# A change to a kernel

A Trainium2 kernel in raw Bass. Each change is traced through the code before it is run; then its result is given, and at the end why.

## The inputs

From the reference program:

~~~python
D_MODEL = 1024
BATCH = 1
SEQ = 256
DEPTH = 1
MEM_TOKENS = 256
EPS = 1e-6
MLA_HEADS = 8
MLA_NOPE = 64
MLA_ROPE = 32
MLA_V = 64
MLA_Q_RANK = 256
MLA_KV_RANK = 128
ROPE_BASE = 10000.0
Q_BLOCK = 128
HY_WIDTH = D_MODEL - MLA_HEADS * MLA_V
HY_ORDER = 2
HY_DIRS = 2
HY_BANDS = 16
HY_EMB = 1 + 2 * HY_BANDS
HY_FFN = 64
HY_TARGET = 1e-2
HY_FAST_PCT = 0.3
HY_SLOW_PCT = 1.5
OFF_Q = 0
OFF_KV = OFF_Q + MLA_Q_RANK
OFF_KR = OFF_KV + MLA_KV_RANK
OFF_HY = OFF_KR + MLA_ROPE
IN_COLS = OFF_HY + 3 * HY_WIDTH
MEM_HEADS = 4
MEM_HEAD_DIM = D_MODEL // MEM_HEADS
N_GROUPS = 4
EXPERTS_PER_GROUP = 8
TOP_K_IN_GROUP = 2
D_EXPERT = 256
D_MIX = D_MODEL
D_LRU = D_MIX // 2
D_ATTN = D_MIX - D_LRU
N_LRU_BLOCKS = 8
LRU_BLOCK = D_LRU // N_LRU_BLOCKS
CONV_WIDTH = 4
LRU_C = 8.0
N_HEADS = 8
HEAD_DIM = D_ATTN // N_HEADS
MOBA_BLOCK = 256
MOBA_TOPK = 3
Q_CHUNK = 32
REL_BUCKETS = 32
REL_MAX_DIST = 128
N_EXPERTS = N_GROUPS * EXPERTS_PER_GROUP
EXPERT_TOPK = 2
MOE_ROWS = 128
N_MOD = 6
def setup_inputs(seed=0):
    out = dict(first_inputs(seed))
    for name, value in second_inputs(seed + 1).items():
        if name != "x":
            out[name + "_2"] = value
    return out
def setup_inputs(seed=0):
    import zlib
    import numpy as np
    out = dict(_drawn_inputs(seed))
    spreads = {}
    factors = {'q_norm_g': 2.975,
     'hy_freq': 5.737,
     'attn_out_g': 3.166,
     'hy_out_g': 2.954,
     'cross_norm_g': 8.0,
     'mem_norm_g': 5.685,
     'ffn_norm_g': 3.702,
     'b_route_group': 7.656,
     'b_route_expert': 4.25,
     'final_norm_g': 20.798,
     'b_ada_2': 3.617,
     'conv_b_2': 8.0,
     'w_gate_a_2': 3.259,
     'b_gate_a_2': 64.0,
     'b_gate_x_2': 23.312,
     'rel_bias_2': 2.814,
     'norm_lru_g_2': 94.589,
     'norm_attn_g_2': 79.118,
     'ln1_b_2': 2.69,
     'b_router_group_2': 38.42,
     'b_router_expert_2': 60.756,
     'ln2_b_2': 2.76}
    for name, (base, spread) in spreads.items():
        noise = np.random.default_rng([zlib.crc32(name.encode()), seed]).standard_normal(out[name].shape)
        drawn = base * np.exp(spread * noise) if base else spread * noise
        out[name] = __import__('jax').numpy.asarray(drawn.astype(out[name].dtype))
    for name, factor in factors.items():
        out[name] = (out[name] * factor).astype(out[name].dtype)
    return out
~~~

## The kernel

This version passes the check below. Parts that the changes do not touch are left out, as marked.

~~~python
import itertools
from contextlib import ExitStack
import concourse.bass as bass
import numpy as np
from concourse import mybir
F32 = mybir.dt.float32
F32R = mybir.dt.float32r
I32 = mybir.dt.int32
ALU = mybir.AluOpType
ACT = mybir.ActivationFunctionType
AXX = mybir.AxisListType.X
P = 128
S = 256
D = 1024
KD = D // P
TT = S // P
H1, NOPE, ROPE, VD = 8, 64, 32, 64
# ... lines 18 to 22 left out
XH, XHD = 4, 256
G, EPG = 4, 8
NE = G * EPG
FE = 256
NPAIR = 2 * S
WIN = {1: 32, 2: 64}
PAD = 64
SORTED = NPAIR + PAD
NX = {b: NPAIR // w for b, w in WIN.items()}
XSTART, XEXPERT, XRANK, XCOUNT = {1: NE, 2: NE - 1}, {1: NE + 16, 2: 2 * NE - 1}, {1: NE + 40, 2: 2 * NE + 7}, {1: NE + 32, 2: 2 * NE + 15}
XORDER, TURNED = NE, 8
RING = 4
# ... lines 35 to 38 left out
BUCKETS, MAX_DIST = 32, 128
# ... lines 40 to 63 left out
def _tables():
# ... lines 65 to 74 left out
    put("iota", np.tile(np.arange(NPAIR), (P, 1)))
# ... lines 76 to 90 left out
    scale = (NOPE + ROPE) ** -0.5
# ... lines 92 to 123 left out
    onehot = np.zeros((P, 2 * S), f)
    onehot[bucket, np.arange(2 * S)] = 1
    return t, dft, filt, feat, onehot
UNITS = [("filt", 2048 + 2048 + 512 + 64 + 256 + 64 + 64), ("lat", KD * LAT), ("hy0", KD * HW), ("hy1", KD * HW), ("hy2", KD * HW),
# ... lines 128 to 137 left out
FEAT = S + 2 * FFN
# ... lines 139 to 154 left out
EXPERT = {1: (6, 7, 5, 0), 2: (4, 5, 6, 7)}
# ... lines 156 to 164 stand in the diff
           ("ga", 2, (5, 6)), ("gx", 2, (7, 0)), ("ak", 2, (1, 2)), ("g1r", 2, (3, 4))]
# ... lines 166 to 189 left out
ADA_SETS = {_i: _s for _s in ((0, 7), (7, 9), (9, 10), (10, 12)) for _i in range(*_s)}
# ... lines 191 to 204 left out
NORMS = [(_t, 2) for _t in ("xn_x", "xn_m", "ao_n", "z_n", "xn_c", "xn_r1", "xn_u", "xn_r2")]
def upto(order, tag, t=None):
    n = 0
    for name, w in order:
        if name == tag:
            return n + (w if t is None else t + 1)
        n += w
    raise KeyError(tag)
def two_blocks(nc, A, out):
    ctx = ExitStack()
    with ctx:
# ... lines 216 to 218 left out
        def sem(name):
            if name not in made:
                made[name] = ctx.enter_context(nc.semaphore(name))
            return made[name]
        tab = sb("tab", [P, NTAB])
        col = sb("col", [P, NCOL])
        X = sb("X", [P, TT, D])
        ROW = sb("ROW", [P, TT * D])
# ... lines 227 to 244 left out
        bias_rows = nc.dram_tensor("bias_rows", (H1, 2 * S), F32, kind="Internal").ap()
        def three(ap, a):
            return ap.rearrange("p (a b) -> p a b", a=a)
        HT = three(HTf[:, :], KD)
        XN = three(XNf[:, :], TT)
        def T(name, rows=P):
            return tab[0:rows, TAB_AT[name]:TAB_AT[name] + dict(TABS)[name]]
        def C(name, k=0, w=1, rows=P):
            return col[0:rows, COL_AT[name] + k:COL_AT[name] + k + w]
        ident, ones, stack = T("ident"), T("ones"), T("stack")
# ... lines 255 to 259 left out
        def area(at, n):
            assert at + n <= AR
            return arena[:, at:at + n]
# ... lines 263 to 295 left out
        xsT, behind = three(area(0, KD * SORTED), KD), three(area(KD * SORTED + NPAIR + 2048, 2048), 4)
        at = 2 * KD * SORTED
        gu_sb = area(at, 512)
        expert_at = at
        def expert_tiles(b):
            w = WIN[b]
            return (w, area(expert_at + 512, 4 * w), area(expert_at + 768, 2 * w), three(area(expert_at + 3328, 2 * w), 2),
                    area(expert_at + 2048, 2 * KD * w).rearrange("p (i k w) -> p i k w", i=2, k=KD))
# ... lines 304 to 307 left out
        sel = three(area(at + 3584, 1024), TT)
        y_high, y_low, y_gated = area(at + 1024, 512), area(at + 1536, 512), area(KD * SORTED + NPAIR, 512)
        onto = {1: three(area(at + 2560, 512), 2), 2: three(area(KD * SORTED, 512), 2)}
        listed, listed_x = [area(at + 3072 + 64 * q, 64).rearrange("p (e c) -> p e c", c=2) for q in range(2)]
# ... lines 312 to 325 stand in the diff
            assert route_at + used["route"] <= AR
# ... lines 327 to 339 left out
        def take(pe, stage, j=0):
            b, use = place(stage, j)
            assert use == taken[b], (stage, j, taken)
            taken[b] += 1
            if use:
                pe.wait_ge(sem(f"bank_free{b}"), use)
            return bank[b]
        def full(last, stage, j=0):
            last.then_inc(sem(f"bank_full{place(stage, j)[0]}"), 1)
        def got(eng, stage, j=0):
            b, use = place(stage, j)
            eng.wait_ge(sem(f"bank_full{b}"), use + 1)
            return bank[b]
        def free(last, stage, j=0):
            last.then_inc(sem(f"bank_free{place(stage, j)[0]}"), 1)
        def ready(eng, stage, j=0):
            b, use = place(stage, j)
            eng.wait_ge(sem(f"bank_free{b}"), use + 1)
        def expert_banks(b):
            return [bank[i] for i in EXPERT[b]]
# ... lines 360 to 383 left out
        def R(ap):
            return bass.AP(rounded[ap.tensor.name], ap.offset, ap.ap)
# ... lines 386 to 432 left out
        gmx, gex, gsum, pgrp = route(2), three(route(8), TT), route(2), route(2)
# ... lines 434 to 436 left out
        m1, m2, i1, i2, ex2 = [route(2) for _ in range(5)]
        w_both = route(4)
        w1, w2 = w_both[:, 0:2], w_both[:, 2:4]
# ... lines 440 to 445 left out
        counts, starts, nx, xincl, xex = [route(32) for _ in range(5)]
# ... lines 447 to 458 stand in the diff
        block = ctx.enter_context(nc.Block())
        W_MOE = [A["experts"], A["experts_2"]]
        @block.sync
        def _(sp):
# ... lines 463 to 465 left out
            def experts(b):
                base = MOE_AT[b]
                w = W_MOE[b]
                if b == 0:
                    sp.wait_ge(sem("skip_z"), TT * ORDER)
                    for j in range(2):
# ... lines 472 to 483 stand in the diff
                                 ).then_inc(sem(f"outside{n % 2}"), 16)
# ... lines 485 to 490 stand in the diff
                    filled("cnt2")
                    beside_ring(2, 1)
# ... lines 493 to 507 stand in the diff
                    return w[bass.ds(e, 1)].rearrange("a p f -> p (a f)")
                for e in range(RING + ways, first):
# ... lines 510 to 542 left out
            at = dict(UNITS)["filt"] - FEAT
# ... lines 544 to 572 left out
        def _(pe):
            mm, tr = nc.tensor.matmul, nc.tensor.transpose
            def occupy(stage, j, n, w=ident, x=T("iota")[:, 0:256]):
                b, use = place(stage, j)
                if use:
                    pe.wait_ge(sem(f"bank_free{b}"), use)
                for _ in range(n):
                    mm(bank[b][:, 0:256], w, x, start=True, stop=True)
# ... lines 581 to 583 left out
                    pe.wait_ge(sem("normed"), upto(NORMS, ready_sem, t))
# ... lines 585 to 818 left out
                        pe.wait_ge(sem("normed"), upto(NORMS, "ao_n" if j < 2 else "z_n", t))
# ... lines 820 to 870 left out
            def moe(b):
# ... lines 872 to 884 left out
                full(last, f"rt{b}")
# ... lines 886 to 892 stand in the diff
                if b == 2:
                    pe.wait_ge(sem("diag2"), 2)
                def start_sum(js):
                    for j in js:
                        acc[j] = take(pe, f"sct{b}", j)
# ... lines 898 to 904 stand in the diff
                    mm(out, T("tri"), M12, start=True, stop=False)
# ... lines 906 to 916 left out
# ... lines 917 to 954 stand in the diff
                    if b == 2:
                        for k in range(KD):
                            for g in range(2):
                                last = mm(gu_bank[g * wide:(g + 1) * wide, 0:256], xw[:, k, :],
                                          w[k // 4][:, k % 4, g * 256:(g + 1) * 256], start=k == 0, stop=k == KD - 1)
# ... lines 960 to 966 stand in the diff
                    for c in range(4 if b == 1 else 2):
                        last = tr(guT_bank[:, c * P:(c + 1) * P], gu_sb[:, c * P:(c + 1) * P], ident)
                    return last
# ... lines 970 to 1002 left out
                ways = 3 - b
# ... lines 1004 to 1007 left out
                def beside_ring(e):
                    return e - RING + 2 * (b - 1) if isinstance(e, int) and RING <= e < RING + ways else None
                def gate_arrived(e, r):
                    n = beside_ring(e)
                    if n is not None:
                        pe.wait_ge(sem(f"outside{n % 2}"), 48 * b)
                        return outside[n][0]
                    q = rung(e, r)
                    i = base + r - ways * in_turn(e)
                    pe.wait_ge(sem(f"slot_full{slot(base + q)}"), (e - r) * (16 // RING) + 16 * (i // RING + 1))
                    return halves(ring[:, slot(base + q), :])
# ... lines 1019 to 1027 left out
                def step(e, r, first=()):
                    if 1 not in first:
# ... lines 1030 to 1032 left out
                        gu_T().then_inc(sem(f"guT_done{b}"), 1)
# ... lines 1034 to 1051 stand in the diff
                        gu_T().then_inc(sem(f"guT_done{b}"), 1)
# ... lines 1053 to 1056 left out
                        down(down_arrived(e - 1, (r - 1) % RING)).then_inc(sem(f"down_done{b}"), 1)
# ... lines 1058 to 1063 stand in the diff
                    for r in range(RING):
# ... lines 1065 to 1069 left out
                pe.wait_ge(sem(f"hb{b}"), last_step + 1)
                down(down_arrived(last_step, last_step % RING), hb_x[b], list_bank).then_inc(sem(f"down_done{b}"), 1)
                pe.wait_ge(sem(f"y_low{b}"), last_step)
                to_tokens(0).then_inc(sem(f"to_tokens{b}"), 1)
                with pe.If(n > 0):
# ... lines 1075 to 1089 stand in the diff
                        to_tokens(0).then_inc(sem(f"to_tokens{b}"), 1)
# ... lines 1091 to 1213 left out
        def _(act):
            A_ = nc.scalar.activation
            steps = [0]
            def link(ins):
                steps[0] += 1
                ins.then_inc(sem("act_step"), 1)
                act.wait_ge(sem("act_step"), steps[0])
# ... lines 1221 to 1454 left out
                half_squares("mo", 0, t, ssq_r)
# ... lines 1456 to 1486 stand in the diff
                def gate_silu():
# ... lines 1488 to 1490 left out
                def silu(e):
                    act.wait_ge(sem("gsum1" if b == 1 else "guT_done2"), e + 1)
                    gate_silu().then_inc(sem(f"silu{b}"), 1)
                def evac_gu(e, first=False):
                    act.wait_ge(sem(f"gu_done{b}"), e + 1)
# ... lines 1496 to 1509 left out
                for e in range(RING):
# ... lines 1511 to 1532 stand in the diff
                act.wait_ge(sem("routed"), 2 * b - 1)
# ... lines 1534 to 1536 left out
                if b == 1:
                    act.wait_ge(sem("cur1"), NE)
                    act.wait_ge(sem("down_done1"), NE)
                    A_(R(y_last), list_bank[:, :], ACT.Copy, scale=cur[:, 1, 1:2]).then_inc(sem("y_high1"), 1)
                if b == 2:
                    act.wait_ge(sem("y_gated2"), NE)
# ... lines 1543 to 1551 stand in the diff
                        else:
# ... lines 1553 to 1570 left out
            act.wait_ge(sem("bias_out"), 16)
# ... lines 1572 to 1612 left out
            A_(th[:, :, :], th[:, :, :], ACT.Sqrt).then_inc(sem("mult"), 1)
# ... lines 1614 to 1702 left out
        def _(dve):
# ... lines 1704 to 1706 left out
            def link(ins):
                steps[0] += 1
                ins.then_inc(sem("dve_step"), 1)
                dve.wait_ge(sem("dve_step"), steps[0])
# ... lines 1711 to 1717 left out
                    V.tensor_scalar(dst(t), src(t), rstd[:, t:t + 1], None, ALU.mult).then_inc(sem("normed"), 1)
# ... lines 1719 to 1997 left out
                    V.tensor_scalar(XN[:, t, :], X[:, t, :], rstd[:, t:t + 1], None, ALU.mult).then_inc(sem("normed"), 1)
# ... lines 1999 to 2051 left out
            def window(e, i, table=0, top=NPAIR):
                return dve.value_load(tabi[0:1, bass.ds(table + e, 1)] if not isinstance(e, int)
                                      else tabi[0:1, table + e:table + e + 1], min_val=0, max_val=top)
            def moe(b):
                if b == 1:
                    scaled("r", dev_r, rstd_r, "xn_r1")
                    gain, shift = (lambda k: C("ffn_norm_g", k)), None
# ... lines 2059 to 2071 stand in the diff
                lg = three(ps[:, 0:128], TT)[:, :, 0:G + NE]
# ... lines 2073 to 2103 left out
                free(of_tokens(got(dve, f"cnt{b}")), f"cnt{b}")
# ... lines 2105 to 2136 stand in the diff
                    if k == KD - 1:
                        sorted_part(k, ps, slice(0, WIN[b])).then_inc(sem("pad"), 1)
                    free(sorted_part(k, ps, slice(WIN[b] if k == KD - 1 else 0, NPAIR)), f"gx{b}", k)
                if b == 2:
                    sorted_out(1)
                rank_of_slot(b, iota[:, 0:WIN[b]]).then_inc(sem("lists"), 1)
                if b == 1:
                    ready(dve, "adac8")
                    ready(dve, "adac9")
# ... lines 2146 to 2166 stand in the diff
                def to_slots(e, i, first=False, lists=listed, column=None):
# ... lines 2168 to 2189 left out
                gu_bank, guT_bank, d_bank, list_bank = expert_banks(b)
                def gate_sum():
                    return V.reduce_sum(three(gu_sum, 4),
                                        guT_bank[:, :].rearrange("p (c g w) -> p c w g", c=4, g=P // wide), AXX)
# ... lines 2194 to 2199 left out
                        dve.wait_ge(sem("guT_done1"), e + 1)
                        gate_sum().then_inc(sem("gsum1"), 1)
# ... lines 2202 to 2206 left out
                c1, s1, x1, xi1, xe1 = counts[r, :], starts[r, :], nx[r, :], xincl[r, :], xex[r, :]
# ... lines 2208 to 2212 left out
                shift, moved = XNf[0:1, 1600:1600 + NE - TURNED], XNf[0:1, 1632:1632 + NE - 1 - TURNED]
# ... lines 2214 to 2221 left out
                    V.tensor_copy(tabi[0:1, XORDER + TURNED - 1:XORDER + TURNED], T("iota")[r, TURNED - 1:TURNED])
# ... lines 2223 to 2256 left out
                    link(V.tensor_tensor(mk, mk, each(T("iota")[r, 0:NE]), ALU.mult))
# ... lines 2258 to 2295 left out
                last_step = NE - 1
                xi = 0
# ... lines 2298 to 2316 left out
                else:
# ... lines 2318 to 2327 left out
                    dve.wait_ge(sem("bias_out"), 16)
                    dve.wait_ge(sem("y_high1"), NE)
                    V.scalar_tensor_tensor(out=R(y_last_low), in0=list_bank[:, :], scalar=cur[:, 1, 1:2], in1=R(y_last),
                                           op0=ALU.mult, op1=ALU.subtract).then_inc(sem("y_low1"), 1)
                dve.wait_ge(sem(f"gu_done{b}"), last_step + 1)
                with dve.If(extras > 0):
                    with dve.Fori(0, extras) as j:
# ... lines 2335 to 2349 stand in the diff
                                      ).then_inc(sem(f"cur{b}"), 1)
                        dve.wait_ge(sem(f"cur{b}"), j * 3 + (last_step + 4))
                        dve.wait_ge(sem(f"to_tokens{b}"), j + last_step)
# ... lines 2353 to 2355 left out
                        if b == 2:
                            dve.wait_ge(sem("extra_down2"), j + 2)
                            gated(xi).then_inc(sem("extra_d2"), 1)
# ... lines 2359 to 2361 left out
            def gained(j, total=None):
# ... lines 2363 to 2365 left out
                cols = slice((j % 2) * 512, (j % 2 + 1) * 512)
# ... lines 2367 to 2382 left out
                V.tensor_scalar(XN[:, t, :], X[:, t, :], mean, rstd_n[0][:, t:t + 1], sub, ALU.mult).then_inc(sem("normed"), 1)
# ... lines 2384 to 2448 left out
            dve.wait_ge(sem("mult"), 1)
# ... lines 2450 to 2588 left out
                                ).then_inc(sem("normed"), 1)
# ... lines 2590 to 2592 left out
            def last_norm(t, mean, sub):
# ... lines 2594 to 2599 left out
                for u in range(2):
                    cols = slice(u * 512, (u + 1) * 512)
# ... lines 2602 to 2614 left out
        def _(pool):
            G_ = nc.gpsimd
            steps = [0]
            def link(ins):
                steps[0] += 1
                ins.then_inc(sem("pool_step"), 1)
                pool.wait_ge(sem("pool_step"), steps[0])
# ... lines 2622 to 2655 left out
                    pool.wait_ge(sem("skip_z"), TT * n + t + 1)
# ... lines 2657 to 2663 stand in the diff
            pool.wait_ge(sem("mask_row"), 1)
# ... lines 2665 to 2667 left out
            pool.dma_start(ROW[:, 0:1024], A["gates_w"]).then_inc(sem("gates_w"), 16)
# ... lines 2669 to 2692 left out
def _arrays(i):
    t, dft, filt, feat, onehot = _tables()
# ... lines 2695 to 2698 left out
    cols = []
# ... lines 2700 to 2751 left out
~~~

## The check

Each version is built for the chip and then run in the instruction-level simulator with its race detector on. The run must end, and the outputs must be finite and agree with the reference within bounds. A version can fail by a data race, a semaphore race, a deadlock, NaN or inf, wrong values, a read of memory that it has not written, or a refusal by the build. The simulator fills memory that was never written with NaN and refuses most reads of bytes that still belong to an earlier tile. The race detector takes semaphore waits and drains, with what follows from them, as order. Queue order serves between TensorE's matmuls and transposes, except in the row-tile case below; on another engine it does not order a compute instruction's write after an earlier compute instruction's read, whatever the distance. It also counts as data races, when nothing orders them, two engines on one PSUM bank and 32-partition quadrant, reads included; two matmuls from different row tiles of one tiling mode into one bank and quadrant; and two Pool instructions in which different Q7 cores both read or both write the same 16 partitions, the cores being counted from each operand's start partition. A wait on an engine's compute instruction covers its earlier compute instructions. Most reads of SBUF or PSUM bytes last written under another tensor's name are refused, padding included.

## Change 1, to the kernel above

~~~diff
--- before.py
+++ after.py
@@ -156,9 +156,8 @@
 def _moe_stages(b):
     one = b == 1
     return [(f"rT{b}", 4, ((5, 6, 1, 0), (7, 4, 5, 6))[b - 1])] + [(f"rt{b}", 1, ((2,), (4,))[b - 1]), (f"rl{b}", 1, ((3,), (5,))[b - 1])] \
-        + ([("cnt1", 1, (7,)), ("cns1", 1, (0,)), ("sct1", 4, (1, 2, 3, 4))] if one else [("sct2", 4, (0, 1, 2, 3)), ("cnt2", 1, (6,)), ("cns2", 1, (7,))]) \
-        + [(f"gx{b}", 8, ((5, 6, 7, 0, 5, 6, 7, 0), (4, 5, 6, 7, 4, 5, 6, 7))[b - 1])] \
-        + ([("slots1", 1, (0,)), ("bias", 1, (5,))] if one else [("slots2", 1, (5,))])
+        + ([("bias", 1, (5,)), ("cnt1", 1, (0,)), ("cns1", 1, (7,)), ("sct1", 4, (1, 2, 3, 4)), ("slots1", 1, (7,))] if one else
+           [("sct2", 4, (0, 1, 2, 3)), ("cnt2", 1, (6,)), ("cns2", 1, (7,)), ("gx2", 8, (4, 5, 6, 7, 4, 5, 6, 7)), ("slots2", 1, (5,))])
 STAGES += _moe_stages(1)
 STAGES += [("ada10", 1, (1,))]
 STAGES += [("uT", 4, (3, 4, 5, 6)), ("xl", 2, (7, 0)), ("adac11", 1, (2,)), ("aq", 2, (3, 4)),
@@ -312,14 +311,16 @@
         hb_x = {b: three(area(at + 3456, 2 * w), 2) for b, w in WIN.items()}
         y_last, y_last_low = area(at + 5632, 512), area(at + 6144, 512)
         turn_x, cur = area(at + 3200, 64), three(area(at + 3296, 4), 2)
-        ranked = {b: area(at + 4608, 512).rearrange("p (q g s) -> p q g s", q=4, s=w) for b, w in WIN.items()}
-        pairs = area(at + 5120, 256).rearrange("p (q e c) -> p q e c", q=4, c=2)
-        alpha = area(at + 5376, P)
+        ranked = {b: area(o, 512).rearrange("p (q g s) -> p q g s", q=4, s=WIN[b]) for b, o in ((1, at + 4672), (2, at + 4608))}
+        sorted_at, picked = three(area(at + 3584, TT * (NPAIR + WIN[1])), TT), area(8704, 128).rearrange("p (i t w) -> p i t w", i=2, t=TT)
+        rows_sb = area(8192, 512)
+        pairs = area(at + 5184, 256).rearrange("p (q e c) -> p q e c", q=4, c=2)
+        alpha = area(at + 5440, P)
         xn_high = three(area(KD * SORTED + NPAIR, 2048), TT)
         xn_low = three(area(KD * SORTED + NPAIR + 2048, 2048), TT)
         diag2 = three(HTf[:, 0:1024], KD)
         oneh, relb, brow = area(at + 5632, 512), area(at + 5504, H1), area(at + 6144, 512)
-        turned = area(0, S)
+        turned = {1: area(8832, S), 2: area(0, S)}
         route_at = at + 6656
         def route(n):
             used["route"] += n
@@ -447,12 +448,11 @@
         g2half = route(512)
         pos_both = route(4)
         pos1, pos2 = pos_both[:, 0:2], pos_both[:, 2:4]
-        mk8, tm8, mk8b = [{1: three(x1, NX[1]), 2: three(XNf[:, 512 * q:512 * q + NX[2] * NE], NX[2])}
-                          for q, x1 in enumerate((area(KD * SORTED, 512), area(at + 3584, 512), area(at + 4096, 512)))]
+        mk8, tm8, mk8b = [{1: three(area(4096 + 512 * q, 512), NX[1]),
+                           2: three(XNf[:, 512 * q:512 * q + NX[2] * NE], NX[2])} for q in range(3)]
         xst, xid, xrk = [{1: area(at + 5632 + q, 16), 2: XNf[:, 1536 + q:1552 + q]} for q in (0, 16, 32)]
-        by_tile = three(area(KD * SORTED + NPAIR, 4096), 4)
-        outside = (((three(XNf[:, :], 4), three(HTf[:, :], 4)), ROW[:, :]),
-                   ((by_tile[:, :, 0:512], by_tile[:, :, 512:1024]), X[:, :, :].rearrange("p t d -> p (t d)")),
+        outside = (((three(area(4096, 2048), 4), three(area(6144, 2048), 4)), ROW[:, :]),
+                   ((three(area(0, 2048), 4), three(area(2048, 2048), 4)), HTf[:, :]),
                    ((three(HTf[:, :], 4), X[:, :, :].rearrange("p t (q c) -> p (t q) c", q=2)),
                     xn_low.rearrange("p t d -> p (t d)")))
         prod4, rank4 = route(128).rearrange("p (k t e) -> p k t e", k=2, t=TT), route(4)
@@ -472,12 +472,12 @@
                         k, use = place("mixT", j)
                         sp.wait_ge(sem(f"bank_full{k}"), use + 1)
                     sp.dma_start(outside[0][1], w[RING, :, GU:SLOT]).then_inc(sem("outside0"), 16)
-                for e in range(RING):
+                first = 3 * RING
+                ways = 2 - b
+                def in_ring(e):
                     load(base + e, w[e, :, 0:GU], GU)
                     sp.dma_start(ring[:, slot(base + e), GU:SLOT], w[e, :, GU:SLOT]
                                  ).then_inc(sem(f"slot_down{e}"), 16)
-                first = 3 * RING
-                ways = 2 - b
                 def beside_ring(n, q):
                     e = RING + n % 2
                     sp.dma_start(outside[n][0][q], three(w[e, :, q * GU // 2:(q + 1) * GU // 2], 4)
@@ -485,6 +485,12 @@
                 def filled(stage, j=0):
                     k, use = place(stage, j)
                     sp.wait_ge(sem(f"bank_full{k}"), use + 1)
+                for e in range(RING):
+                    if b == 0 and e == 2:
+                        filled(f"xv{XH - 1}")
+                        for q in range(2):
+                            beside_ring(0, q)
+                    in_ring(e)
                 if b == 1:
                     filled("rt2")
                     beside_ring(2, 0)
@@ -493,15 +499,10 @@
                     filled("gx2", KD - 1)
                     sp.dma_start(outside[2][1], w[RING, :, GU:SLOT]).then_inc(sem("outside0"), 16)
                 else:
-                    sp.wait_ge(sem("xn_low"), TT)
+                    for q in range(2):
+                        beside_ring(1, q)
                     filled("rt1")
-                    for q in range(2):
-                        beside_ring(0, q)
-                    filled("cns1")
                     sp.dma_start(outside[1][1], w[RING + 1, :, GU:SLOT]).then_inc(sem("outside1"), 16)
-                    for q in range(2):
-                        filled("gx1", 4 * q + 3)
-                        beside_ring(1, q)
                 def in_order(at_):
                     e = sp.value_load(tabi[0:1, bass.ds(at_, 1)] if not isinstance(at_, int) else tabi[0:1, at_:at_ + 1],
                                       min_val=0, max_val=NE - 1)
@@ -886,7 +887,7 @@
                 ps = take(pe, f"rl{b}")
                 ready(pe, f"rt{b}")
                 for t in range(TT):
-                    last = mm(ps[:, t * 64:t * 64 + G + NE], turned[:, t * P:(t + 1) * P], stack[:, 0:G + NE],
+                    last = mm(ps[:, t * 64:t * 64 + G + NE], turned[b][:, t * P:(t + 1) * P], stack[:, 0:G + NE],
                               start=True, stop=True)
                 full(last, f"rl{b}")
                 acc = {}
@@ -898,7 +899,12 @@
                         mm(acc[j][:, :], ident if b == 1 else alpha, X[:, j // 2, (j % 2) * 512:(j % 2 + 1) * 512],
                            start=True, stop=False)
                 start_sum(range(3 if b == 1 else 4))
-                occupy(f"cnt{b}", 0, 2)
+                if b == 1:
+                    pe.wait_ge(sem("onehot"), 32)
+                    pe.wait_ge(sem("mask_row"), 1)
+                    ps = take(pe, "bias")
+                    full(mm(ps[0:H1, :], relb[0:BUCKETS + 1, :], oneh[0:BUCKETS + 1, :], start=True, stop=True), "bias")
+                occupy(f"cnt{b}", 0, b)
                 pe.wait_ge(sem("hot"), 2 * b - 1)
                 ps = take(pe, f"cnt{b}")
                 def token_places(out, more):
@@ -917,38 +923,54 @@
                 for t in range(TT):
                     last = mm(ps[:, 2 * NE:4 * NE], ones, hits[:, t, 0:2 * NE], start=t == 0, stop=t == TT - 1)
                 full(last, f"cns{b}")
-                occupy(f"gx{b}", 0, 1 if b == 1 else 2)
+                if b == 2:
+                    occupy("gx2", 0, 2)
                 def gather(k, t):
                     for i, x in enumerate((xn_high, xn_low)):
                         last = mm(gx[k][:, :], R(x[:, t, k * P:(k + 1) * P]), R(sel[:, t, :]),
                                   start=t + i == 0, stop=t + i == TT)
                     if t:
                         full(last, f"gx{b}", k)
-                gx = [take(pe, f"gx{b}", k) for k in range(3)]
-                for t in range(TT):
-                    pe.wait_ge(sem(f"sel{b}"), t + 1)
-                    pe.wait_ge(sem("xn_low"), TT * (b - 1) + t + 1)
-                    for k in range(3):
-                        gather(k, t)
-                for k in range(3, KD):
-                    gx.append(take(pe, f"gx{b}", k))
+                def gather_all():
                     for t in range(TT):
-                        gather(k, t)
-                for k in range(KD - 1):
-                    ready(pe, f"gx{b}", k)
-                pe.wait_ge(sem("pad"), 3 * b)
+                        pe.wait_ge(sem("sel2"), t + 1)
+                        pe.wait_ge(sem("xn_low"), t + 1)
+                        for k in range(3):
+                            gather(k, t)
+                    for k in range(3, KD):
+                        gx.append(take(pe, "gx2", k))
+                        for t in range(TT):
+                            gather(k, t)
+                    for k in range(KD - 1):
+                        ready(pe, "gx2", k)
+                    pe.wait_ge(sem("pad"), 5)
+                if b == 2:
+                    gx = [take(pe, "gx2", k) for k in range(3)]
+                    gather_all()
                 def beside_first():
                     pe.wait_ge(sem("lists"), b)
                     ps = take(pe, f"slots{b}")
                     full(slot_lists(b, ps), f"slots{b}")
-                    if b == 1:
-                        pe.wait_ge(sem("onehot"), 32)
-                        pe.wait_ge(sem("mask_row"), 1)
-                        ps = take(pe, "bias")
-                        full(mm(ps[0:H1, :], relb[0:BUCKETS + 1, :], oneh[0:BUCKETS + 1, :], start=True, stop=True), "bias")
                 gu_bank, guT_bank, d_bank, list_bank = expert_banks(b)
                 wide, gu_sum, sg, hb, xwin = expert_tiles(b)
                 sides = P // wide
+                def token_rows(i):
+                    for h in range(2):
+                        for t in range(TT):
+                            g = wide * (2 * h + t)
+                            last = mm(list_bank[g:g + wide, :], picked[:, i, t, :], XN[:, t, h * 512:(h + 1) * 512], start=True, stop=True)
+                    return last
+                def rows_T():
+                    for c in range(4):
+                        last = tr(list_bank[:, c * P:(c + 1) * P], rows_sb[:, c * P:(c + 1) * P], ident)
+                    return last
+                def gather_rows(e, i):
+                    pe.wait_ge(sem("picked"), e + 1)
+                    pe.wait_ge(sem("xwin1"), e * 2)
+                    token_rows(i).then_inc(sem("gathered"), 1)
+                def gather_T(e):
+                    pe.wait_ge(sem("rows_sb"), e + 1)
+                    rows_T().then_inc(sem("rows_T"), 1)
                 def halves(w):
                     return three(w[:, 0:GU // 2], 4), three(w[:, GU // 2:GU], 4)
                 def gate_up(xw, w):
@@ -960,7 +982,7 @@
                         return last
                     for k in range(KD):
                         g = wide * (k % sides)
-                        last = mm(gu_bank[g:g + wide, :], xw[:, k, :], w[k // 4][:, k % 4, :],
+                        last = mm(gu_bank[g:g + wide, :], xw[:, 2 * (k % 4) + k // 4, :], w[k // 4][:, k % 4, :],
                                   start=k < sides, stop=k >= KD - sides)
                     return last
                 def gu_T():
@@ -1034,18 +1056,24 @@
                         if b == 2 and isinstance(e, int) and e == last_step:
                             pe.wait_ge(sem("extra_x2"), 1)
                             slot_lists(b, list_bank).then_inc(sem("list2"), 1)
+                        if b == 1 and not (isinstance(e, int) and e == last_step):
+                            gather_T(e + 1)
+                    first_window = isinstance(e, int) and e == 0
+                    if b == 1:
+                        pe.wait_ge(sem("xwin1"), e * 2 + 2)
+                    elif not first_window:
+                        pe.wait_ge(sem("xwin2"), e)
+                    gate_up(xsT[:, :, 0:wide] if first_window and b == 2 else xwin[:, r % 2], gate_arrived(e, r)).then_inc(sem(f"gu_done{b}"), 1)
+                    if first_window:
                         if b == 1:
-                            for _ in range(1 if isinstance(e, int) and e < unrolled else 3):
-                                mm(list_bank[:, 0:256], ident, T("iota")[:, 0:256], start=True, stop=True)
-                    first_window = isinstance(e, int) and e == 0
-                    if not first_window:
-                        pe.wait_ge(sem(f"xwin{b}"), e)
-                    gate_up(xsT[:, :, 0:wide] if first_window else xwin[:, r % 2], gate_arrived(e, r)).then_inc(sem(f"gu_done{b}"), 1)
-                    if first_window:
+                            gather_rows(1, 1)
+                            gather_T(1)
                         beside_first()
                     if 0 not in first:
                         pe.wait_ge(sem(f"y_low{b}"), e - 1)
                         to_tokens(r % 2).then_inc(sem(f"to_tokens{b}"), 1)
+                    if b == 1 and not (isinstance(e, int) and e + 2 > last_step):
+                        gather_rows(e + 2, r % 2)
                     if isinstance(e, int) and e == last_step:
                         pe.wait_ge(sem(f"hb{b}"), e)
                         pe.wait_ge(sem(f"gu_sb{b}"), e + 1)
@@ -1058,6 +1086,12 @@
                 unrolled = 2 * RING
                 last_step = NE - 1
                 looped = NE - RING
+                if b == 1:
+                    ready(pe, "cnt1")
+                    pe.wait_ge(sem("picked"), 1)
+                    token_rows(0).then_inc(sem("gathered"), 1)
+                    gather_T(0)
+                    ready(pe, "rT1", 1)
                 for e in range(unrolled):
                     step(e, e % RING, ({0: (0, 1), 1: (0,)}).get(e, ()))
                 with pe.Fori(unrolled, looped - RING + 1, RING) as e0:
@@ -1075,15 +1109,19 @@
                     with pe.Fori(0, n) as j:
                         w = ring[:, slot(base + 4 - 2 * b), :]
                         pe.wait_ge(sem(f"extra_x{b}"), j + b)
+                        if b == 1:
+                            pe.wait_ge(sem("y_low1"), NE)
+                            token_rows(0).then_inc(sem("gathered"), 1)
+                            gather_T(j + NE)
+                            pe.wait_ge(sem("xwin1"), j * 2 + 2 * NE + 2)
                         pe.wait_ge(sem(f"extra_w{b}"), j * 16 + 16)
                         gate_up(xwin[:, 0], halves(w)).then_inc(sem(f"extra_gu{b}"), 1)
                         if b == 1:
-                            pe.wait_ge(sem("y_low1"), NE)
                             slot_lists(b, list_bank)
                         pe.wait_ge(sem(f"extra_gs{b}"), j + 1)
                         if b == 2:
                             slot_lists(b, gu_bank)
-                        gu_T().then_inc(sem(f"extra_gT{b}"), 1)
+                        gu_T().then_inc(sem(f"guT_done{b}"), 1)
                         pe.wait_ge(sem(f"extra_h{b}"), j + 1)
                         down(w[:, GU:SLOT], hb_x[b]).then_inc(sem(f"extra_down{b}"), 1)
                         pe.wait_ge(sem(f"extra_d{b}"), j * (b + 1) + (b + 1))
@@ -1456,31 +1494,37 @@
             high(act, "mo1", (3,))
             link(A_(idle, eps_2, ACT.Sqrt))
             deviations("mo", ssq_r, eps_r, dev_r, 2)
+            def rows_out(e):
+                act.wait_ge(sem("gathered"), e + 1)
+                A_(rows_sb, expert_banks(1)[3][:, :], ACT.Copy).then_inc(sem("rows_sb"), 1)
             def moe(b):
                 if b == 1:
                     gain, shift = (lambda k: C("ffn_norm_g", k)), None
                 else:
                     gain, shift = (lambda k: mod[:, 32 + k:33 + k]), (lambda k: mod[:, 24 + k:25 + k])
-                act.wait_ge(sem("normed"), upto(NORMS, f"xn_r{b}", 0))
-                A_(R(xn_high[:, 0, :]), XN[:, 0, :], ACT.Copy).then_inc(sem("xn_high"), 1)
                 if b == 2:
+                    act.wait_ge(sem("normed"), upto(NORMS, "xn_r2", 0))
+                    A_(R(xn_high[:, 0, :]), XN[:, 0, :], ACT.Copy).then_inc(sem("xn_high"), 1)
                     A_(alpha, ident, ACT.Copy, scale=ALPHA).then_inc(sem("diag2"), 1)
                 channel_evac(f"rT{b}", HT, 4, gain, shift)
-                A_(R(xn_high[:, 1, :]), XN[:, 1, :], ACT.Copy).then_inc(sem("xn_high"), 1)
+                if b == 2:
+                    A_(R(xn_high[:, 1, :]), XN[:, 1, :], ACT.Copy).then_inc(sem("xn_high"), 1)
                 ps = got(act, f"rt{b}")
-                free(A_(turned, ps[:, 0:S], ACT.Copy), f"rt{b}")
+                free(A_(turned[b], ps[:, 0:S], ACT.Copy), f"rt{b}")
                 link(A_(idle, eps_2, ACT.Exp))
                 act.wait_ge(sem("logits"), 2 * b - 1)
                 A_(ex2, m2, ACT.Exp).then_inc(sem("logit_exp"), 1)
                 act.wait_ge(sem("logits"), 2 * b)
                 A_(gex, cand4, ACT.Exp).then_inc(sem("logit_exp"), 1)
-                for k in (0, 1, 2, 3, 4, 6) if b == 1 else range(0, KD, 2):
-                    ps = got(act, f"gx{b}", k)
-                    if shift is None:
-                        last = A_(xsT[:, k, 0:NPAIR], ps[:, :], ACT.Copy, scale=gain(k))
-                    else:
-                        last = A_(xsT[:, k, 0:NPAIR], ps[:, :], ACT.Identity, scale=gain(k), bias=shift(k))
-                    free(last, f"gx{b}", k)
+                if b == 1:
+                    rows_out(0)
+                    ps = got(act, "bias")
+                    free(A_(brow[0:H1, :], ps[0:H1, :], ACT.Copy), "bias")
+                    ready(act, "bias")
+                    act.dma_start(bias_rows, brow[0:H1, :]).then_inc(sem("bias_out"), 16)
+                for k in range(0, KD * (b - 1), 2):
+                    ps = got(act, "gx2", k)
+                    free(A_(xsT[:, k, 0:NPAIR], ps[:, :], ACT.Identity, scale=gain(k), bias=shift(k)), "gx2", k)
                 gu_bank, guT_bank, d_bank, list_bank = expert_banks(b)
                 wide, gu_sum, sg, hb, xwin = expert_tiles(b)
                 gu_cols = 512 if b == 1 else 256
@@ -1511,22 +1555,25 @@
                     if e >= 1:
                         silu(e - 1)
                     evac_gu(e, e == 0)
+                    if b == 1:
+                        if e == 0:
+                            rows_out(1)
+                        rows_out(e + 2)
                     if e >= 1:
                         weigh(e - 1, (e - 1) % 2)
-                    elif b == 1:
-                        ps = got(act, "bias")
-                        free(A_(brow[0:H1, :], ps[0:H1, :], ACT.Copy), "bias")
-                        ready(act, "bias")
-                        act.dma_start(bias_rows, brow[0:H1, :]).then_inc(sem("bias_out"), 16)
                 looped = NE - RING
                 with act.Fori(RING, looped - RING + 1, RING) as e0:
                     for r in range(RING):
                         silu(e0 + (r - 1))
                         evac_gu(e0 + r)
+                        if b == 1:
+                            rows_out(e0 + (r + 2))
                         weigh(e0 + (r - 1), (r - 1) % 2)
                 for e in range(looped, NE - 1):
                     silu(e - 1)
                     evac_gu(e)
+                    if b == 1 and e + 2 < NE:
+                        rows_out(e + 2)
                     weigh(e - 1, (e - 1) % 2)
                 silu(NE - 2)
                 evac_gu(NE - 1)
@@ -1543,9 +1590,11 @@
                     A_(R(y_last), y_gated, ACT.Copy).then_inc(sem("y_high2"), 1)
                 with act.If(n > 0):
                     with act.Fori(0, n) as j:
+                        if b == 1:
+                            rows_out(j + NE)
                         act.wait_ge(sem(f"extra_gu{b}"), j + 1)
                         A_(gu_sb[:, 0:gu_cols], gu_bank[:, 0:gu_cols], ACT.Copy).then_inc(sem(f"extra_gs{b}"), 1)
-                        act.wait_ge(sem("extra_sum1" if b == 1 else "extra_gT2"), j + 1)
+                        act.wait_ge(sem("gsum1" if b == 1 else "guT_done2"), j + NE + 1)
                         gate_silu().then_inc(sem(f"extra_s{b}"), 1)
                         if b == 1:
                             act.wait_ge(sem("extra_down1"), j + 2)
@@ -2059,13 +2108,29 @@
                 else:
                     gain, shift = (lambda k: mod[:, 32 + k:33 + k]), (lambda k: mod[:, 24 + k:25 + k])
                 V.memset(ahead_of[:, :, 0:1], 0.0)
+                def scaled_tokens(e, i):
+                    x = expert_tiles(1)[4][:, i]
+                    V.reduce_sum(x, expert_banks(1)[3][:, :].rearrange("p (k t w) -> p k w t", k=KD, t=TT), AXX).then_inc(sem("xwin1"), 1)
+                    dve.wait_ge(sem("xwin1"), e * 2 + 1)
+                    by_half = x.rearrange("p (c h) w -> p c h w", h=2)
+                    gains = C("ffn_norm_g", 0, KD).rearrange("p (h c) -> p c h", h=2)
+                    return V.tensor_tensor(by_half, by_half, gains.unsqueeze(3).broadcast_to([P, 4, 2, WIN[1]]), ALU.mult)
+                def tokens_in(e, i):
+                    dve.wait_ge(sem("rows_T"), e + 1)
+                    if not (isinstance(e, int) and e < 2):
+                        dve.wait_ge(sem("gu_done1"), e - 1)
+                    scaled_tokens(e, i).then_inc(sem("xwin1"), 1)
+                def pick(e, i):
+                    s = window(e, i)
+                    V.tensor_copy(picked[:, i], sorted_at[:, :, bass.ds(s, WIN[1])]).then_inc(sem("picked"), 1)
                 channel_evac(f"rT{b}", HT, 4, gain, shift)
                 def split_low(t):
-                    dve.wait_ge(sem("xn_high"), TT * (b - 1) + t + 1)
+                    dve.wait_ge(sem("xn_high"), t + 1)
                     V.tensor_tensor(R(xn_low[:, t, :]), XN[:, t, :], R(xn_high[:, t, :]), ALU.subtract
                                     ).then_inc(sem("xn_low"), 1)
-                split_low(0)
-                split_low(1)
+                if b == 2:
+                    split_low(0)
+                    split_low(1)
                 ps = got(dve, f"rl{b}")
                 dve.wait_ge(sem("bias_r"), 32)
                 dve.wait_ge(sem("zeros"), 3)
@@ -2105,32 +2170,53 @@
                 ready(dve, f"cnt{b}")
                 link(V.reduce_sum(pos_both, prod4.rearrange("p k t e -> p (k t) e"), AXX))
                 iota = T("iota")
-                for t in range(TT):
-                    link(V.tensor_scalar(R(sel[:, t, :]), iota, pos1[:, t:t + 1], None, ALU.is_equal))
-                    V.scalar_tensor_tensor(out=R(sel[:, t, :]), in0=iota, scalar=pos2[:, t:t + 1], in1=R(sel[:, t, :]),
-                                           op0=ALU.is_equal, op1=ALU.add).then_inc(sem(f"sel{b}"), 1)
-                dve.wait_ge(sem("logit_exp"), 2 * b - 1)
-                dve.wait_ge(sem("logit_exp"), 2 * b)
-                link(V.reduce_sum(gsum, gex, AXX))
-                link(V.reciprocal(pgrp, gsum))
-                link(V.tensor_scalar(w2, ex2, 1.0, None, ALU.add))
-                link(V.reciprocal(w1, w2))
-                link(V.tensor_tensor(w1, w1, pgrp, ALU.mult))
-                link(V.tensor_tensor(w2, w1, ex2, ALU.mult))
+                def places(to, n, t):
+                    return V.tensor_scalar(to, iota[:, 0:n], pos1[:, t:t + 1], None, ALU.is_equal)
+                def second_places(to, n, t):
+                    return V.scalar_tensor_tensor(out=to, in0=iota[:, 0:n], scalar=pos2[:, t:t + 1], in1=to, op0=ALU.is_equal, op1=ALU.add)
+                if b == 2:
+                    for t in range(TT):
+                        link(places(R(sel[:, t, :]), NPAIR, t))
+                        second_places(R(sel[:, t, :]), NPAIR, t).then_inc(sem("sel2"), 1)
+                else:
+                    places(picked[:, 0, 0, :], WIN[1], 0)
+                    link(places(picked[:, 0, 1, :], WIN[1], 1))
+                    second_places(picked[:, 0, 0, :], WIN[1], 0)
+                    second_places(picked[:, 0, 1, :], WIN[1], 1).then_inc(sem("picked"), 1)
+                    places(sorted_at[:, 0, 0:NPAIR], NPAIR, 0)
+                    link(places(sorted_at[:, 1, 0:NPAIR], NPAIR, 1))
+                    second_places(sorted_at[:, 0, 0:NPAIR], NPAIR, 0)
+                    second_places(sorted_at[:, 1, 0:NPAIR], NPAIR, 1)
+                    tokens_in(0, 0)
+                    V.memset(sorted_at[:, :, NPAIR:NPAIR + WIN[1]], 0.0).then_inc(sem("pad"), 1)
+                def weights():
+                    dve.wait_ge(sem("logit_exp"), 2 * b - 1)
+                    dve.wait_ge(sem("logit_exp"), 2 * b)
+                    link(V.reduce_sum(gsum, gex, AXX))
+                    link(V.reciprocal(pgrp, gsum))
+                    link(V.tensor_scalar(w2, ex2, 1.0, None, ALU.add))
+                    link(V.reciprocal(w1, w2))
+                    link(V.tensor_tensor(w1, w1, pgrp, ALU.mult))
+                    link(V.tensor_tensor(w2, w1, ex2, ALU.mult))
+                if b == 2:
+                    weights()
                 ps = got(dve, f"cns{b}")
                 V.tensor_copy(tabi[0:1, 0:NE], ps[0:1, 3 * NE:4 * NE]).then_inc(sem("pad"), 1)
                 V.tensor_copy(counts[0:1, :], ps[0:1, 2 * NE:3 * NE])
                 V.tensor_copy(starts[0:1, :], ps[0:1, 3 * NE:4 * NE])
+                if b == 1:
+                    dve.wait_ge(sem("pad"), 2)
+                    pick(1, 1)
                 free(of_tokens(ps), f"cns{b}")
                 ready(dve, f"cns{b}")
                 link(V.reduce_sum(rank4, prod4.rearrange("p k t e -> p (k t) e"), AXX))
+                if b == 1:
+                    weights()
                 V.tensor_tensor(pairs[:, :, :, 0].rearrange("p (k t) e -> p k t e", k=2), M_both,
                                 T("negt").unsqueeze(1).unsqueeze(3).broadcast_to([P, 2, TT, NE]), ALU.mult)
                 V.tensor_tensor(pairs[:, :, :, 1], M_both.rearrange("p k t e -> p (k t) e"),
                                 w_both.unsqueeze(2).broadcast_to([P, 4, NE]), ALU.mult)
                 def sorted_part(k, ps, cols):
-                    if shift is None:
-                        return V.tensor_scalar(xsT[:, k, cols], ps[:, cols], gain(k), None, ALU.mult)
                     return V.tensor_scalar(xsT[:, k, cols], ps[:, cols], gain(k), shift(k), ALU.mult, ALU.add)
                 def sorted_out(k):
                     ps = got(dve, f"gx{b}", k)
@@ -2146,21 +2232,31 @@
                     link(V.tensor_scalar(mod[:, 8:16], mod[:, 8:16], 1.0, None, ALU.add))
                     V.tensor_scalar(mod[:, 32:40], mod[:, 32:40], 1.0, None, ALU.add).then_inc(sem("mod"), 1)
                 wide, gu_sum, sg, hb, xwin = expert_tiles(b)
-                V.memset(xsT[:, :, NPAIR:SORTED], 0.0).then_inc(sem("pad"), 1)
-                dve.wait_ge(sem("pad"), 3 * b - 2)
-                second = window(1, 1)
-                for k in range(5 if b == 1 else 3, KD, 2):
-                    sorted_out(k)
-                dve.wait_ge(sem("pad"), 3 * b)
-                for k in range(0, KD):
-                    ready(dve, f"gx{b}", k)
-                V.tensor_copy(xwin[:, 1], xsT[:, :, bass.ds(second, wide)]).then_inc(sem(f"xwin{b}"), 1)
+                if b == 1:
+                    tokens_in(1, 1)
+                    pick(2, 0)
+                    pick(3, 1)
+                if b == 2:
+                    V.memset(xsT[:, :, NPAIR:SORTED], 0.0).then_inc(sem("pad"), 1)
+                    dve.wait_ge(sem("pad"), 3)
+                    second = window(1, 1)
+                    for k in range(3, KD, 2):
+                        sorted_out(k)
+                    dve.wait_ge(sem("pad"), 5)
+                    for k in range(0, KD):
+                        ready(dve, "gx2", k)
+                    V.tensor_copy(xwin[:, 1], xsT[:, :, bass.ds(second, wide)]).then_inc(sem("xwin2"), 1)
                 free(slots_out(listed, got(dve, f"slots{b}")), f"slots{b}")
                 ready(dve, f"slots{b}")
                 if b == 2:
                     for j in range(2):
                         ready(dve, "g2r", j)
                 def x_window(e, i):
+                    if b == 1:
+                        tokens_in(e, i)
+                        if not (isinstance(e, int) and e + 2 >= NE):
+                            pick(e + 2, i)
+                        return
                     s = window(e, i)
                     dve.wait_ge(sem(f"gu_done{b}"), e - 1)
                     V.tensor_copy(xwin[:, i], xsT[:, :, bass.ds(s, wide)]).then_inc(sem(f"xwin{b}"), 1)
@@ -2335,15 +2431,17 @@
                         s = dve.value_load(tabi[0:1, bass.ds(XSTART[b] + (b - 1) + j, 1)], min_val=0, max_val=NPAIR)
                         rank = dve.value_load(tabi[0:1, bass.ds(XRANK[b] + (b - 1) + j, 1)], min_val=0, max_val=S - wide)
                         ex = dve.value_load(tabi[0:1, bass.ds(XEXPERT[b] + (b - 1) + j, 1)], min_val=0, max_val=NE - 1)
-                        V.tensor_copy(xwin[:, xi], xsT[:, :, bass.ds(s, wide)])
+                        V.tensor_copy(xwin[:, xi] if b == 2 else picked[:, 0], (xsT if b == 2 else sorted_at)[:, :, bass.ds(s, wide)])
                         V.tensor_copy(turn_x[:, 0:wide], iota[:, bass.ds(rank, wide)]).then_inc(sem(f"cur{b}"), 1)
                         dve.wait_ge(sem(f"cur{b}"), j * 3 + (last_step + 2))
                         rank_of_slot(b, turn_x[:, 0:wide]).then_inc(sem(f"extra_x{b}"), 1)
                         if b == 1:
-                            dve.wait_ge(sem("extra_gT1"), j + 1)
-                            gate_sum().then_inc(sem("extra_sum1"), 1)
+                            dve.wait_ge(sem("rows_T"), j + NE + 1)
+                            scaled_tokens(j + NE, 0).then_inc(sem("xwin1"), 1)
+                            dve.wait_ge(sem("guT_done1"), j + NE + 1)
+                            gate_sum().then_inc(sem("gsum1"), 1)
                         else:
-                            dve.wait_ge(sem("extra_gT2"), j + 1)
+                            dve.wait_ge(sem("guT_done2"), j + NE + 1)
                         slots_out(listed_x, list_bank if b == 1 else gu_bank).then_inc(sem(f"cur{b}"), 1)
                         dve.wait_ge(sem(f"cur{b}"), j * 3 + (last_step + 3))
                         V.tensor_copy(cur[:, xi, :], listed_x[:, bass.ds(ex, 1), :].rearrange("p e c -> p (e c)")
@@ -2657,7 +2755,7 @@
             root(["m"], ssq_m, rstd_m, D, EPS1, "m")
             root(["ao"], ssq_o[:, 0:2], rstd_o[:, 0:2], HW, EPS1, "ao")
             root(["z"], ssq_o[:, 2:4], rstd_o[:, 2:4], HW, EPS1, "z")
-            got(pool, "rt1")
+            got(pool, f"xv{XH - 1}")
             pool.dma_start(oneh, A["onehot"]).then_inc(sem("onehot"), 16)
             pool.dma_start(relb[0:BUCKETS, :], A["rel_bias_2"]).then_inc(sem("onehot"), 16)
             G_.memset(relb[BUCKETS:BUCKETS + 1, :], NEG).then_inc(sem("mask_row"), 1)
~~~

### Trace

1. The hunks, in order.
- `_moe_stages`: block 1 loses `gx1`; `bias` moves first on bank 5, `cnt1` to bank 0, `cns1` and `slots1` to bank 7.
- Tiles: new `sorted_at`, `picked`, `rows_sb`, `turned[1]`; `ranked[1]`, `pairs`, `alpha` shift by 64.
- `mk8/tm8/mk8b[1]` move to 4096..5632; `outside[0]`, `outside[1]` move to arena 0..8192 and `HTf`.
- SP: `beside_ring(0)` after `xv3`, `beside_ring(1)` after the ring loads, the down part into `HTf` after `rt1`.
- PE: `bias` matmul earlier; gather only for b = 2; new `token_rows`, `rows_T` on `list_bank`; semaphores `picked`, `gathered`, `rows_sb`, `rows_T`, `xwin1`; the extras reuse `guT_done`.
- ACT: `rows_out`; `xn_high` only for b = 2; bias evacuation earlier; extras wait on `gsum1`/`guT_done2`.
- DVE: `scaled_tokens`, `tokens_in`, `pick`, `places`; `pad` counts change; extras rewritten.
- Pool: the `oneh`/`relb` loads follow `xv3`.

2. Addresses. `SORTED` = 576, `KD*SORTED` = 4608, `at` = 9216. `rows_sb` 8192..8704, `picked` 8704..8832, `turned[1]` 8832..9088, all under 9216. `sorted_at` is at+3584..at+4672 (2×544), `ranked[1]` ..5184, `pairs` ..5440, `alpha` ..5568, `oneh` from 5632. `alpha` now overlaps `relb` (at+5504), but `alpha` is written only for b = 2, long after the bias matmul. `route_at` is unchanged, so nothing grows.

3. Does `mk8[1]` collide with weights? `mk8/tm8/mk8b[1]` occupy 4096..5632, and `outside[0][0][0]` is `area(4096, 2048)`, the first half of the gate and up weights of expert `RING` = 4. `gate_arrived` reads them in step 4 (`n = e - RING` = 0). The DVE lines that write `mk8` (2223 to 2256) are largely left out, with their waits. They come after the slot lists and serve the extras; a wait on `gu_done1` there cannot be confirmed or denied. Open, not a finding.

4. Early loads. `beside_ring(0, q)` writes 4096..8192 after `filled("xv3")`, and `beside_ring(1, q)` writes 0..4096 after that. Earlier users of those bytes are in lines 263 to 295, left out. `HTf` is loaded after `filled("rt1")`, whose matmuls are the last block 1 readers of `HT` as far as printed. `XNf` is no longer overwritten, which `token_rows` needs. `outside0` gets 3×16 = 48 and `outside1` 48, matching `48 * b`.

5. Banks. `EXPERT[1]` = (6, 7, 5, 0): `list_bank` is bank 0, also `cnt1`. PE does `ready(pe, "cnt1")` before `token_rows(0)`. `gu_bank` 6 was `rT1` j = 1: `ready(pe, "rT1", 1)`. `d_bank` 5 holds `bias`: ACT frees it and runs `rows_out(1)` later; PE waits `rows_sb >= 2` in step 0 before any `down`. Bank 7: `cns1`, then `slots1` through `take`. Closed.

6. `token_rows` operands. `picked[:, i, t, :]` is [128, 32], the moving operand [128, 512], output partitions g = 0, 32, 64, 96: column tiles of one row tile, different quadrants, each `start=True`. After the transposes column = c·128 + h·64 + t·32 + w, so index k' = 2c + h holds channel chunk 4h + c. `gate_up` reads `2 * (k % 4) + k // 4`: c = k % 4, h = k // 4, chunk k. `gains` "(h c) -> c h" gives gain 4h + c. The sum over t is right because each slot has one token. Values agree.

7. Semaphore counts for expert e: `picked`, `gathered`, `rows_sb`, `rows_T` reach e+1, `xwin1` 2e+1 then 2e+2. DVE order: places (picked 1), `tokens_in(0)`, pick 1, `tokens_in(1)`, pick 2, pick 3, then `x_window(e)`: `tokens_in(e)`, pick e+2, last pick 31 at e = 29. PE: `gather_rows(e+2)` in step e up to 29, `gather_T(e+1)` up to step 30; ACT `rows_out(e+2)` up to e = 29. Totals 32, `xwin1` 64. Extras at j = 0: `rows_out(32)` waits 33, `gather_T` 33, `xwin1` 65 and 66 = `j*2 + 2*NE + 2`. `guT_done` is 32 after the main steps, so `j + NE + 1` fits. `pad`: block 1 gives 2, block 2 gives 3, 4, 5, as waited.

8. Deadlock at the start? PE `token_rows(0)` needs picked 1 and `cnt1` free, both earlier on DVE; ACT `rows_out(0)` follows the two `logit_exp` steps, which need `logits` from DVE before `cnt`. `cns1` is filled by PE beforehand. In step 0, `gather_rows(1)` needs picked 2 and `xwin1 >= 2`; ACT does `evac_gu(0)`, `rows_out(1)`; DVE `tokens_in(1)`, picks, then `slots1`, which needs `lists` (before `tokens_in(1)`). `gather_rows(2)` needs picked 3, `xwin1 >= 4`. No cycle.

9. Bank 0 exclusion. `token_rows(e)` waits `xwin1 >= 2e`, covering the DVE reduce of e−1; ACT waits `gathered`; `rows_T` waits `rows_sb`; DVE waits `rows_T`. `rows_sb` rewrite follows `gathered` e+1, whose PE instruction covers `rows_T(e-1)`. The final `down` into `list_bank` follows `xwin1 >= 64` in step 31. Closed.

10. `picked` rewrite. `pick(e+2, i)` follows the wait `rows_T >= e+1`, which covers `token_rows(e)`. `pick(3, 1)` follows `rows_T >= 2`. `xwin[:, i]` rewrite waits `gu_done1 >= e-1`. `pick(1, 1)` waits `pad >= 2`, covering `sorted_at`, the memset and `tabi`. In the `places` chain the `link` on the second instruction covers the first. All ordered.

11. Extras. `V.tensor_copy(picked[:, 0], ...)` follows all main gathers; `extra_x1` covers it. PE `token_rows(0)` overwrites bank 0 after `y_low1 >= NE`. `slot_lists` into bank 0 follows `xwin1 >= 66`. On trip j+1, `token_rows` follows the PE wait on `extra_d1`, later than the DVE `slots_out`. `scaled_tokens(j+NE, 0)` writes `xwin[:, 0]` after `rows_T`, which covers the prior `gate_up`. ACT's `y_last` read precedes the DVE's through `y_high1`. No gap appears.

12. Removed blocks. With `gx1` went the DVE waits on banks 5, 6, 7, 0 and the `xn_high` waits. PE reads `XN` after its own `rT1` waits on `normed`. `xn_high`/`xn_low` are renumbered to t+1. The `oneh` area (at+5632) is shared with `xst[1]`, `y_last`, and `brow` with `y_last_low`; the bias matmul now runs earlier, which eases these. In block 2, `turned[2]` at 0 overwrites `BT`, read long before.

13. Weighing. No printed line shows a certain fault: counts, layouts and bank hand-overs agree. The riskiest printed access is the three-engine turn on bank 0, closed by `pe.wait_ge(sem("xwin1"), e * 2)`. The remaining risk is a data race from `mk8[1]` over expert 4's weights or the early loads after `xv3`, whose deciding lines are left out. The forecast is a pass.

Verdict before the run: it passes the check (chance of passing: 62 in 100).

### Result

The version passed the check. It also gave the right result on a Trainium2 chip.

## Why change 1 passed

A near version failed with a data race:

~~~text
RaceCondition: Single-core race (core 0)
READ(arena) without proper synchronization with prior op WRITE(arena) which is DVE instruction #520, but this READ is only synchronized with DVE instructions through #518.
Prior Instruction I-7049 : DVE TensorReduce wait:S[gu_done1]>=R[DVE_DVE_experts_fori_7033_i_snap_7036] out=[dt.float32@arena_set+11520:[[17408, 128], [1, 256]]] in=[dt.float32@bank0_set:[[512, 128], [64, 8], [1, 32], [32, 2]]] op=AluOpType.add axis=AxisListType.X  update:S[dve_step]++1
[cut]
~~~

From that version to this one:

~~~diff
--- before.py
+++ after.py
@@ -967,5 +967,5 @@
                 def gather_rows(e, i):
                     pe.wait_ge(sem("picked"), e + 1)
-                    pe.wait_ge(sem("xwin1"), e)
+                    pe.wait_ge(sem("xwin1"), e * 2)
                     token_rows(i).then_inc(sem("gathered"), 1)
                 def gather_T(e):
@@ -1061,5 +1061,5 @@
                     first_window = isinstance(e, int) and e == 0
                     if b == 1:
-                        pe.wait_ge(sem("xwin1"), e + 1)
+                        pe.wait_ge(sem("xwin1"), e * 2 + 2)
                     elif not first_window:
                         pe.wait_ge(sem("xwin2"), e)
@@ -1114,5 +1114,5 @@
                             token_rows(0).then_inc(sem("gathered"), 1)
                             gather_T(j + NE)
-                            pe.wait_ge(sem("xwin1"), j + NE + 1)
+                            pe.wait_ge(sem("xwin1"), j * 2 + 2 * NE + 2)
                         pe.wait_ge(sem(f"extra_w{b}"), j * 16 + 16)
                         gate_up(xwin[:, 0], halves(w)).then_inc(sem(f"extra_gu{b}"), 1)
@@ -2109,7 +2109,8 @@
                     gain, shift = (lambda k: mod[:, 32 + k:33 + k]), (lambda k: mod[:, 24 + k:25 + k])
                 V.memset(ahead_of[:, :, 0:1], 0.0)
-                def scaled_tokens(i):
+                def scaled_tokens(e, i):
                     x = expert_tiles(1)[4][:, i]
-                    link(V.reduce_sum(x, expert_banks(1)[3][:, :].rearrange("p (k t w) -> p k w t", k=KD, t=TT), AXX))
+                    V.reduce_sum(x, expert_banks(1)[3][:, :].rearrange("p (k t w) -> p k w t", k=KD, t=TT), AXX).then_inc(sem("xwin1"), 1)
+                    dve.wait_ge(sem("xwin1"), e * 2 + 1)
                     by_half = x.rearrange("p (c h) w -> p c h w", h=2)
                     gains = C("ffn_norm_g", 0, KD).rearrange("p (h c) -> p c h", h=2)
@@ -2119,5 +2120,5 @@
                     if not (isinstance(e, int) and e < 2):
                         dve.wait_ge(sem("gu_done1"), e - 1)
-                    scaled_tokens(i).then_inc(sem("xwin1"), 1)
+                    scaled_tokens(e, i).then_inc(sem("xwin1"), 1)
                 def pick(e, i):
                     s = window(e, i)
@@ -2437,5 +2438,5 @@
                         if b == 1:
                             dve.wait_ge(sem("rows_T"), j + NE + 1)
-                            scaled_tokens(0).then_inc(sem("xwin1"), 1)
+                            scaled_tokens(j + NE, 0).then_inc(sem("xwin1"), 1)
                             dve.wait_ge(sem("guT_done1"), j + NE + 1)
                             gate_sum().then_inc(sem("gsum1"), 1)
~~~

The change could most easily break at the block 1 token window `xwin[:, i]`. VectorE writes it with a `reduce_sum` out of `list_bank`, then scales it in place with a `tensor_tensor`. The message names that write: a DVE TensorReduce from `bank0_set` into `arena_set+11520`, which is `expert_at + 2048 + 256`, so `xwin[:, 1]`. It was issued inside the experts loop with `update:S[dve_step]++1`.

The near version ordered the pair with `link`, which waits for `steps[0]`, a Python count fixed when the loop body is traced. On later trips `dve_step` is already past that constant, so the wait orders nothing. The printed part of the message does not name the reader; it is likely the in-place multiply, since the only order that the repair adds stands between the reduce and that multiply.

The Trainium skill, VectorE: DVE Perf Modes, states that the per-op drain does not make a same-engine read-after-write safe, and the message agrees.

The passing version keeps the order with `dve.wait_ge(sem("xwin1"), e * 2 + 1)`, whose target follows the loop register. `xwin1` now rises twice per expert, so the TensorE waits became `e * 2`, `e * 2 + 2` and `j * 2 + 2 * NE + 2`. The printed VectorE `link` calls that remain stand outside the `Fori` loops, except that the lines around the one on `mk` are left out, so its place cannot be read.

The trace in hindsight. No step's conclusion is found false. Step 11 words one access loosely: ScalarE writes `y_last` and reads `list_bank`, and the order through `y_high1` holds. Step 7 decided the forecast: it counted `xwin1` as 2e+1 then 2e+2, 64 after the main steps, and 65 and 66 at j = 0. It did not quote the `e * 2 + 1` wait or say why a loop needs it. Step 13 named `e * 2` as the closing line, whereas the near version's message points to the reduce and its reader.

Steps 3 and 4 rested on left-out lines, and so did parts of steps 5, 8, 11 and 12. The pass settles steps 3 and 4 for the simulated run: the detector found no race for `mk8[1]` over expert 4's weights or for the early loads after `xv3`.

To carry over. When a change puts a dependent pair of VectorE instructions inside a `Fori` body, check that the wait between them has a target computed from the loop index, not a build-time counter as in `link`. Then recount every other wait on that semaphore.
